# Two-layer hybrid backbone: Hyena, SSD, two attentions and gated feed-forward

A Trainium2 kernel in Tile, and a series of changes to it. Each change is traced through the code, then its result is given.

The kernel runs two layers over 768 tokens (512 latent, 256 context); each layer has Hyena, SSD, differential-attention and latent-attention branches, a gated merge, an output projection and a feed-forward part. Most matmul operands are split into a high and a low F32R tile, and such a product is mostly summed from three matmuls in PSUM; the scalar and vector engines drain PSUM and, with GpSimd, do the elementwise work. Most activations live in two rotating pools, `pU` with 39 slots and `pW` with 19, while weights pass through `wpool` with three slots per tag, and gates, spectra and the partial mix are parked in DRAM tiles. The work is written as lists of steps that `stagger`, `zip_steps` and `weave` interleave in emission order. Dependencies between accesses of a tile order the engines, and a tile's slot is handed on when all its accessors are done.

## The inputs

The reference program's inputs, by name, type and shape:

~~~text
x: float32 [1, 512, 1024]
c: float32 [1, 1024]
ctx: float32 [1, 256, 1024]
c_ctx: float32 [1024]
mod_w: float32 [2, 1024, 6144]
mod_b: float32 [2, 6144]
norm_mix_pre: float32 [2, 1024]
norm_mix_post: float32 [2, 1024]
norm_ffn_pre: float32 [2, 1024]
norm_ffn_post: float32 [2, 1024]
w_in: float32 [2, 1024, 9424]
da_lambda: float32 [2, 4, 64]
da_subln: float32 [2, 128]
ssd_conv_w: float32 [2, 5, 1024]
ssd_conv_b: float32 [2, 1024]
ssd_a_log: float32 [2, 2, 8]
ssd_dt_bias: float32 [2, 2, 8]
ssd_d: float32 [2, 8]
ssd_norm: float32 [2, 512]
mla_q_norm: float32 [2, 384]
mla_w_uq: float32 [2, 384, 768]
mla_kv_norm: float32 [2, 256]
mla_w_ukv: float32 [2, 256, 1024]
hy_conv_w: float32 [2, 3, 1536]
hy_conv_b: float32 [2, 1536]
hy_w1: float32 [2, 33, 64]
hy_b1: float32 [2, 64]
hy_freq1: float32 [2, 64]
hy_w2: float32 [2, 64, 64]
hy_b2: float32 [2, 64]
hy_freq2: float32 [2, 64]
hy_w3: float32 [2, 64, 2048]
hy_bias: float32 [2, 2, 512]
w_br_da: float32 [2, 512, 1024]
w_br_ssd: float32 [2, 512, 1024]
w_br_mla: float32 [2, 512, 1024]
w_br_hy: float32 [2, 512, 1024]
w_out: float32 [2, 1024, 1024]
ffn_w1: float32 [2, 1024, 2816]
ffn_w3: float32 [2, 1024, 2816]
ffn_w2: float32 [2, 2816, 1024]
~~~

## The kernel

This version passes the check below. Parts that the changes do not touch are left out, as marked.

~~~python
import math
from contextlib import ExitStack
import numpy as np
import concourse.bass as bass
import concourse.tile as tile
from concourse import mybir
from concourse._compat import with_exitstack
F32 = mybir.dt.float32
F32R = mybir.dt.float32r
I32 = mybir.dt.int32
AF = mybir.ActivationFunctionType
ALU = mybir.AluOpType
AX = mybir.AxisListType.X
PSUM = bass.MemoryType.PSUM
DRAM = bass.MemoryType.DRAM
D = 1024
NLAT = 512
NCTX = 256
T = NLAT + NCTX
NTB = T // 128
NLB = NLAT // 128
EPS = 1e-6
C_DA, C_SSD, C_MLA, C_HY, C_GATE = 0, 1536, 3088, 3792, 5328
FFN = 2816
PC = {}
# ... lines 26 to 30 left out
NPC = _o
TWO_PI = 2.0 * math.pi
# ... lines 33 to 35 left out
MAGIC = 12582912.0
LAT = (0, NLAT)
CTX = (NLAT, T)
@with_exitstack
def tile_hybrid_backbone(ctx: ExitStack, tc: tile.TileContext, a: dict, out: bass.AP, dbg=None, depth=2):
    nc = tc.nc
    V, S, G, PE = nc.vector, nc.scalar, nc.gpsimd, nc.tensor
    const = ctx.enter_context(tc.tile_pool(name="const", bufs=1))
    pers = ctx.enter_context(tc.tile_pool(name="pers", bufs=1))
    wpool = ctx.enter_context(tc.tile_pool(name="wpool", bufs=3))
    pU = ctx.enter_context(tc.tile_pool(name="pU", bufs=39))
    pW = ctx.enter_context(tc.tile_pool(name="pW", bufs=19))
    sm = ctx.enter_context(tc.tile_pool(name="sm", bufs=2))
    psS = ctx.enter_context(tc.tile_pool(name="psS", bufs=3, space=PSUM))
    psA = ctx.enter_context(tc.tile_pool(name="psA", bufs=2, space=PSUM))
    dram = ctx.enter_context(tc.tile_pool(name="dram", bufs=1, space=DRAM))
    def size(shape):
        n = 1
        for d in shape[1:]:
            n *= d
        return n
    def tU(name, shape=(128, T), dt=F32):
        assert size(shape) <= 768, shape
        return pU.tile(list(shape), dt, tag="U", name=name)
    def tW(name, shape=(128, 512), dt=F32):
        assert size(shape) <= 512, shape
        return pW.tile(list(shape), dt, tag="W", name=name)
    def t1(name, shape=(128, 256), dt=F32):
        assert size(shape) <= 256, shape
        return sm.tile(list(shape), dt, tag="s1", name=name, bufs=7)
    def tS(name="pS"):
        return psS.tile([128, 1024], F32, tag="S", name=name)
    def tA(name="pA"):
        return psA.tile([128, 512], F32, tag="A", name=name)
    def f32(ap):
        return ap.bitcast(F32)
    def r32(ap):
        return ap.bitcast(F32R)
    def show(name, ap, sl=None):
        if dbg is not None and name in dbg:
            nc.sync.dma_start(dbg[name] if sl is None else dbg[name][sl], ap)
    def run(steps):
        for s in steps:
            s()
    def weave(main, side):
        main, side = list(main), list(side)
        done = 0
        for i, m in enumerate(main):
            m()
            upto = (i + 1) * len(side) // len(main)
            while done < upto:
                side[done]()
                done += 1
        run(side[done:])
    def zip_steps(x, y):
        out_ = []
        for i in range(max(len(x), len(y))):
            out_ += list(x[i:i + 1]) + list(y[i:i + 1])
        return out_
    def stagger(items, lag=1, order=None):
        items = list(items)
        steps = []
        depth_ = max(len(i) for i in items)
        for t in range(len(items) + (depth_ - 1) * lag):
            for k in order or range(depth_):
                i = t - k * lag
                if 0 <= i < len(items) and k < len(items[i]):
                    steps.append(items[i][k])
        return steps
    cst = const.tile([128, 5, 128], F32, name="cst")
    nc.sync.dma_start(cst, a["cst"])
    ident, tri_f, tri_b, msk_f, msk_b = (cst[:, i, :] for i in range(5))
    ones = const.tile([128, 128], F32, name="ones")
    G.memset(ones, 1.0)
    rope_cell = {}
    ccol = const.tile([128, 8, 2], F32, name="ccol")
    nc.sync.dma_start(ccol, a["ccol"])
    csil = const.tile([128, 8, 2], F32, name="csil")
# ... lines 114 to 116 left out
    c4 = const.tile([128, 8, 4], F32R, name="c4")
    S.copy(c4[:, :, 0:2], csil)
    V.tensor_tensor(c4[:, :, 2:4], csil, f32(c4[:, :, 0:2]), op=ALU.subtract)
    sel = const.tile([4, 2], F32, name="sel")
    nc.sync.dma_start(sel, a["sel"])
    hwt = const.tile([128, 4], F32, name="hwt")
    nc.sync.dma_start(hwt, a["hwt"])
    d_spec = {}
    for l in range(depth):
        d_spec[l, 0] = dram.tile([4, 2, 2, 128, 512], F32, name=f"d_spec{l}_0")
    d_spec[0, 1] = dram.tile([4, 1, 2, 128, 512], F32, name="d_spec0_1")
    d_x = dram.tile([NTB, 128, D], F32, name="d_x")
    d_gate = dram.tile([depth, 2, 2, D], F32, name="d_gate")
    d_act = dram.tile([depth, 2, NTB * 8, 128], F32, name="d_act")
    d_rt = dram.tile([depth, 4 * NTB, 128], F32, name="d_rt")
    d_gt = dram.tile([4, 8, 128, T], F32, name="d_gt")
    d_mix = dram.tile([8, 128, T], F32, name="d_mix")
    def split(hi, lo, src, lo_eng=None):
        S.copy(hi, src)
        (lo_eng or V).tensor_tensor(lo, src, f32(hi), op=ALU.subtract)
    def split_scaled(hi, lo, src, scale):
        S.activation(hi, src, AF.Copy, scale=scale)
        V.scalar_tensor_tensor(lo, src, scale, f32(hi), op0=ALU.mult, op1=ALU.subtract)
    def rstd(ss, n, inv):
        v = sm.tile([128, 24], F32, tag="rs_v", name="rs_v")[:, :n]
        y = sm.tile([128, 24], F32, tag="rs_y", name="rs_y")[:, :n]
        w = sm.tile([128, 24], F32, tag="rs_w", name="rs_w")[:, :n]
# ... lines 144 to 151 left out
    def wload(srcs, nk):
        n = sum(s.shape[1] for s in srcs)
        parts = []
        for k0 in range(0, nk, 4):
            k1 = min(nk, k0 + 4)
            hi = wpool.tile([128, 4, 256], F32R, tag="wh", name="wh")
            lo = wpool.tile([128, 4, 256], F32R, tag="wl", name="wl")
            raw = wpool.tile([128, 4, 256], F32, tag="raw", name="raw")
# ... lines 160 to 168 left out
    def gemm_fm(ps, w, c0, xT, nk, segs):
        for s0, s1 in segs:
            n = 0
            for k in range(nk):
                wh, wl = w(k)
                for wt, xt in ((wh, xT[0][k]), (wh, xT[1][k]), (wl, xT[0][k])):
                    PE.matmul(ps[:, s0:s1], lhsT=wt[:, c0:c0 + 128], rhs=xt[:, s0:s1],
                              start=(n == 0), stop=(n == 3 * nk - 1))
                    n += 1
# ... lines 178 to 188 left out
    def mod_chunk(l, j):
        key = {0: "sh_mix", 1: "sc_mix", 3: "sh_ffn", 4: "sc_ffn"}.get(j)
        c0 = [j * D + q * 256 for q in range(4)]
        cell = {}
        def head(q):
            def go():
                if q == 0 and key:
                    modc[l, key] = pers.tile([128, 8, 2], F32, name=f"mod_{key}_{l}")
                w = wload([a["mod_w"][l][:, c0[q]:c0[q] + 256]], 8)
                ps = tA("ps_mod")
                n = 0
                for k in range(8):
                    for p in range(2):
                        PE.matmul(ps[:4, :256], lhsT=c4[:, k, :], rhs=w(k)[p], start=(n == 0), stop=(n == 15))
                        n += 1
                cell[q] = t1("mrow", (4, 256))
                S.copy(cell[q], ps[:4, :256])
            return go
        def tail(q):
            def go():
                pc = tA("ps_modc")
                PE.matmul(pc[:2, :256], lhsT=sel, rhs=cell[q], start=True, stop=True)
                row = t1("mrow2", (2, 256))
                bias = t1("mbias", (2, 256))
                nc.sync.dma_start(bias, a["mod_b"][l][c0[q]:c0[q] + 256].partition_broadcast(2))
                V.tensor_tensor(row, pc[:2, :256], bias, op=ALU.add)
                cell[q] = row
                if not key:
                    gp = t1("mgp", (2, 256))
                    src = a["norm_mix_post"] if j == 2 else a["norm_ffn_post"]
                    nc.sync.dma_start(gp, src[l][q * 256:(q + 1) * 256].partition_broadcast(2))
                    V.tensor_tensor(row, row, gp, op=ALU.mult)
                    G.dma_start(d_gate[l, j // 3, :, q * 256:(q + 1) * 256], row)
            return go
        def cols(q):
            def go():
                pc = tA("ps_modc")
                for c in range(2):
                    PE.matmul(pc[:, 2 * c:2 * c + 2], lhsT=cell[q][:, c * 128:(c + 1) * 128], rhs=ident[:2, :2],
                              start=True, stop=True)
                V.tensor_copy(modc[l, key][:, 2 * q:2 * q + 2, :], pc[:, 0:4].rearrange("p (a b) -> p a b", b=2))
            return go
        def fin():
            if j in (1, 4):
                nm = PC["mix_pre"] if j == 1 else PC["ffn_pre"]
                V.scalar_tensor_tensor(modc[l, key], modc[l, key], 1.0,
                                       pcol[l][:, nm[0]:nm[1], None].to_broadcast([128, 8, 2]),
                                       op0=ALU.add, op1=ALU.mult)
        return stagger([[head(q), tail(q)] + ([cols(q)] if key else []) for q in range(4)]) + [fin]
# ... lines 238 to 255 left out
    def norm_x(xs, yq):
        ss = sm.tile([128, 2, 2], F32, tag="ssx", name="ssx")
# ... lines 258 to 261 left out
        s2 = sm.tile([128, 2], F32, tag="ssx2", name="ssx2")
# ... lines 263 to 277 left out
    def border_pair(l, kind, p, yq, ssq, gcast, x_src, x_dst, nxt):
        xs = load_x(x_src, p)
        s2 = sm.tile([128, 2], F32, tag="ssx2", name="ssy2")
# ... lines 281 to 291 left out
    def params(l):
        pcol[l] = pers.tile([128, NPC], F32, name=f"pcol{l}")
        nc.sync.dma_start(pcol[l], a["pcol"][l])
    def params2(l):
        lam_init = 0.8 - 0.6 * math.exp(-0.3 * l)
        prow[l] = pers.tile([128, 40], F32, name=f"prow{l}")
# ... lines 298 to 302 left out
        ls = sm.tile([128, 2], F32, tag="lams", name="lams", bufs=1)
        V.tensor_reduce(ls, pr, axis=AX, op=ALU.add)
        S.activation(ls, ls, AF.Exp)
        neglam[l] = pers.tile([128, 1], F32, name=f"neglam{l}")
        V.tensor_tensor(neglam[l], ls[:, 1:2], ls[:, 0:1], op=ALU.subtract)
        V.tensor_scalar(neglam[l], neglam[l], -lam_init, None, op0=ALU.add)
        sub_g[l] = pers.tile([128, 1], F32, name=f"subg{l}")
        V.tensor_scalar(sub_g[l], pcol[l][:, PC["subln"][0]:PC["subln"][1]], 1.0 - lam_init, None, op0=ALU.mult)
        ssd_neg_a[l] = pers.tile([128, 16], F32, name=f"nega{l}")
        S.activation(ssd_neg_a[l], prow[l][:, 16:32], AF.Exp)
        V.tensor_scalar(ssd_neg_a[l], ssd_neg_a[l], -1.0, None, op0=ALU.mult)
        ssd_wh[l] = pers.tile([128, 48], F32, name=f"ssdwh{l}")
# ... lines 315 to 328 left out
    def sin_reduced(dst, arg):
# ... lines 330 to 336 left out
        S.activation(dst, arg, AF.Sin)
    def hy_hidden(l, seq):
        n = NLAT if seq == 0 else NCTX
        hp = t1("hp", (64, 132))
# ... lines 341 to 346 left out
        h1 = tW("hy_h1", (64, 512))[:, :n]
        ps = tA("ps_hid")
        PE.matmul(ps[:64, :n], lhsT=hp[:33, 0:64], rhs=ft[:33, :n], start=True, stop=True)
        V.tensor_scalar(arg, ps[:64, :n], hp[:, 128:129], hp[:, 129:130], op0=ALU.add, op1=ALU.mult)
        sin_reduced(h1, arg)
        ps = tA("ps_hid")
        PE.matmul(ps[:64, :n], lhsT=hp[:, 64:128], rhs=h1, start=True, stop=True)
        V.tensor_scalar(arg, ps[:64, :n], hp[:, 130:131], hp[:, 131:132], op0=ALU.add, op1=ALU.mult)
        sin_reduced(h1, arg)
# ... lines 356 to 359 left out
    def dft(ps, seq, kt, src, nch):
        for par in range(2):
            for cs in range(2):
                o = ps[:, par * 512 + cs * 256:par * 512 + (cs + 1) * 256]
                n = 0
                for c in range(nch):
                    for tp, xp in ((0, 0), (0, 1), (1, 0)):
                        PE.matmul(o, lhsT=tab(seq, par * 2 + cs, tp, c)[:, kt * 128:(kt + 1) * 128],
                                  rhs=src(par, xp, cs, c), start=(n == 0), stop=(n == 3 * nch - 1))
                        n += 1
    def butterfly(d1, d2, ps):
        ev = tW("bf")
        S.copy(ev, ps[:, 0:512])
        V.tensor_tensor(d1, ev, ps[:, 512:1024], op=ALU.add)
        V.tensor_tensor(d2, ev, ps[:, 512:1024], op=ALU.subtract)
    def hy_filter(l, seq):
# ... lines 376 to 378 left out
        def quarter(o, hf):
            st = {}
            def prep():
                c0 = o * 512 + hf * 256
                w3 = tW("w3", (128, 2, 256))
                for r in range(2):
# ... lines 385 to 390 left out
                split(st["wh"], st["wl"], pm)
                st["sq"] = tW("sqacc")
                if (o, hf) == (0, 0):
                    hscale[l, seq] = pers.tile([128, 8], F32, name=f"hscale{l}_{seq}")
            def chunk(par, c):
                def go():
                    i = par * nch + c
                    h = hid[l, seq]
                    ps = tA("ps_filt")
                    PE.matmul(ps, lhsT=h[:, i * 128:(i + 1) * 128], rhs=st["wh"], start=True, stop=False)
                    PE.matmul(ps, lhsT=h[0:64, i * 128:(i + 1) * 128], rhs=st["wl"][0:64], start=False, stop=True)
                    dec = t1("dec")
                    nc.sync.dma_start(dec, a["decL" if seq == 0 else "decC"][:, i, hf * 256:(hf + 1) * 256])
                    pm = tW("pm", (128, 2, 256))
                    V.tensor_tensor(pm, ps.rearrange("p (a b) -> p a b", a=2),
                                    dec[:, None, :].to_broadcast([128, 2, 256]), op=ALU.mult)
                    pmf = pm.rearrange("p a b -> p (a b)")
                    st["f", par, c, 0], st["f", par, c, 1] = tU("pmh", (128, 512), F32R), tU("pml", (128, 512), F32R)
                    split(st["f", par, c, 0], st["f", par, c, 1], pmf)
                    if i == 0:
                        for d in range(2):
                            sl = slice(d * 256, (d + 1) * 256)
                            S.activation(st["sq"][:, sl], pm[:, d], AF.Square, scale=hwt[:, d:d + 1])
                    else:
                        S.activation(pmf, pmf, AF.Square, scale=hwt[:, 2:3])
                        G.tensor_tensor(st["sq"], st["sq"], pmf, op=ALU.add)
                return go
            def norm():
                ps = tA("ps_nrm")
                for ct in range(2):
                    for d in range(2):
                        PE.matmul(ps[:, ct:ct + 1], lhsT=st["sq"][:, d * 256 + ct * 128:d * 256 + (ct + 1) * 128],
                                  rhs=ones[:, 0:1], start=(d == 0), stop=(d == 1))
                ss = sm.tile([128, 2], F32, tag="ssx2", name="hss")
                V.tensor_copy(ss, ps[:, 0:2])
                r = rstd(ss, 2, 1.0)
                V.tensor_scalar(hscale[l, seq][:, o * 4 + hf * 2:o * 4 + hf * 2 + 2], r, 1.0 / n, None, op0=ALU.mult)
            def spec(kt):
                def go():
                    ps = tS("ps_spec")
                    dft(ps, seq, kt, lambda par, part, cs, c: st["f", par, c, part][:, cs * 256:(cs + 1) * 256], nch)
                    g = [tU("spec", (128, 512)) for _ in range(2)]
                    butterfly(g[0], g[1], ps)
                    for i in range(2):
                        G.dma_start(d_spec[l, seq][o * 2 + hf, kt, i], g[i])
                return go
            ch = [chunk(par, c) for par in range(2) for c in range(nch)]
            def first():
                prep()
            def second():
                run(ch)
            def third():
                norm()
                for kt in range(nch):
                    spec(kt)()
            return [first, second, third]
        return stagger([quarter(o, hf) for hf in range(2) for o in range(2)], order=(0, 2, 1))
    def conv_taps(dst, ps, w, b, segs, K):
        h = K // 2
        for s0, s1 in segs:
            S.activation(dst[:, s0:s1], ps[:, s0:s1], AF.Identity, scale=w(h), bias=b)
            n = s1 - s0
            for j in range(K):
                d = j - h
                if d == 0:
                    continue
                lo, hi = s0 + max(0, -d), s0 + min(n, n - d)
                V.scalar_tensor_tensor(dst[:, lo:hi], ps[:, lo + d:hi + d], w(j), dst[:, lo:hi],
                                       op0=ALU.mult, op1=ALU.add)
    def hyena_in(l, hT, hf, st, segs):
        steps = []
        w0, b0 = PC["hy_w"][0], PC["hy_b"][0]
        cell = {}
        def one(i, ct):
            def go():
                if ct == 0:
                    c0 = C_HY + i * 512 + hf * 256
                    cell["w"] = wload([a["w_in"][l][:, c0:c0 + 256]], 8)
                st[i, ct] = tU(f"hy_in{i}")
                ps = tS("ps_hyin")
                gemm_fm(ps, cell["w"], ct * 128, hT, 8, segs)
                gt = i * 4 + hf * 2 + ct
                conv_taps(st[i, ct], ps, lambda j: pcol[l][:, w0 + j * 12 + gt:w0 + j * 12 + gt + 1],
                          pcol[l][:, b0 + gt:b0 + gt + 1], segs, 3)
# ... lines 475 to 477 left out
        return steps
    def hyena_conv(l, hf, st, seqs, oT):
        steps = []
        def ztr(seq, cell):
            def go():
                nch = 2 if seq == 0 else 1
                t0 = 0 if seq == 0 else NLAT
                for par in range(2):
                    cell["z", par, 0] = tW("zh", (128, nch, 256), F32R)
                    cell["z", par, 1] = tW("zl", (128, nch, 256), F32R)
                    ps = tA("ps_ztr")
                    for c in range(nch):
                        for ct in range(2):
                            b = t0 + c * 256 + par
                            o = (c * 2 + ct) * 128
                            PE.transpose(ps[:, o:o + 128], st[0, ct][:, b:b + 255:2], ident)
                    split(cell["z", par, 0].rearrange("p a b -> p (a b)"), cell["z", par, 1].rearrange("p a b -> p (a b)"),
                          ps[:, :nch * 256])
            return go
        def fwd(seq, kt, o, cell):
            def go():
                nch = 2 if seq == 0 else 1
                ps = tS("ps_fwd")
                dft(ps, seq, kt, lambda par, part, cs, c: cell["z", par, part][:, c], nch)
                z = [tW("zsp", (128, 2, 256)) for _ in range(2)]
                butterfly(z[0].rearrange("p a b -> p (a b)"), z[1].rearrange("p a b -> p (a b)"), ps)
                y = []
                for i in range(2):
                    g = tW("gsp", (128, 2, 256))
                    nc.sync.dma_start(g.rearrange("p a b -> p (a b)"), d_spec[l, seq][o * 2 + hf, kt, i])
                    p = tW("ysp", (128, 2, 256))
                    V.tensor_tensor(p, z[i], g[:, 0:1].to_broadcast([128, 2, 256]), op=ALU.mult)
# ... lines 510 to 515 left out
                u = []
                for par in range(2):
                    uh, ul = tW("uh", (128, 2, 256), F32R), tW("ul", (128, 2, 256), F32R)
                    split(uh, ul, z[par])
                    u.append((uh, ul))
                cell["u", kt] = u
            return go
        def inv(seq, kt, cell):
            def go():
                nch = 2 if seq == 0 else 1
                m = nch * 128
                if kt == 0:
                    cell["inv"] = tS("ps_inv")
                for ct in range(2):
                    for par in range(2):
                        n = 0
                        uh, ul = cell["u", kt][par]
                        for cs in range(2):
                            for ut, tp in ((uh, 0), (uh, 1), (ul, 0)):
                                w = 4 + cs if par == 0 else 2 + cs
                                PE.matmul(cell["inv"][:, ct * 512 + par * m:ct * 512 + (par + 1) * m],
                                          lhsT=ut[:, cs, ct * 128:(ct + 1) * 128], rhs=tab(seq, w, tp, kt),
                                          start=(kt == 0 and par == 0 and n == 0),
                                          stop=(kt == nch - 1 and par == 1 and n == 5))
                                n += 1
            return go
        def fin(seq, o, cell):
            def go():
                m = 256 if seq == 0 else 128
                t0 = 0 if seq == 0 else NLAT
                for ct in range(2):
                    z = st[0, ct][:, t0:t0 + 2 * m]
                    gt = o * 4 + hf * 2 + ct
                    b0 = PC["hy_bias"][0]
                    zb = tW("zb")[:, :2 * m]
# ... lines 551 to 568 left out
    def ssd_dt(l, hT, q):
        cell = {}
        for nm in ("ac", "ea", "de", "et", "dt"):
            q[nm] = sm.tile([128, 96], F32, tag="ssd_" + nm, name="ssd_" + nm, bufs=1)
# ... lines 573 to 632 left out
        return [proj, tr, fin]
    def ssd_in(l, hT, g, st, segs):
        cell = {}
        def one(kind, ct):
            def go():
                if ct == 0:
                    if kind == 0:
                        c0 = C_SSD + 512 + g * 256
                        cell["w"] = wload([a["w_in"][l][:, c0:c0 + 256]], 8)
                        st["x"] = [tW("ssd_x", (128, 2, 256)) for _ in range(3)]
                    else:
                        c0 = C_SSD + 1024 + g * 128
                        cell["w"] = wload([a["w_in"][l][:, c0:c0 + 128], a["w_in"][l][:, c0 + 256:c0 + 384]], 8)
                ps = tS("ps_ssdin")
                gemm_fm(ps, cell["w"], ct * 128, hT, 8, segs)
                gt = (g * 2 + ct) if kind == 0 else (4 + g if ct == 0 else 6 + g)
                v = tU("ssd_v")
                conv_taps(v, ps, lambda j: ssd_wh[l][:, j * 8 + gt:j * 8 + gt + 1], ssd_wh[l][:, 40 + gt:41 + gt], segs, 5)
                th = tU("ssd_th")
                S.activation(th, v, AF.Tanh)
                V.scalar_tensor_tensor(v, th, 1.0, v, op0=ALU.add, op1=ALU.mult)
                if kind == 1:
                    nm = "BT" if ct == 0 else "CT"
                    st[nm] = [tU("ssd_" + nm, dt=F32R) for _ in range(2)]
                    split(st[nm][0], st[nm][1], v)
                cell[kind, ct] = v
            return go
        def two(kind, ct):
            def go():
                v = cell[kind, ct]
                if kind == 0 or ct == 0:
                    pt = tS("ps_xtr")
                    for tb in range(NTB):
                        PE.transpose(pt[:, tb * 128:(tb + 1) * 128], v[:, tb * 128:(tb + 1) * 128], ident)
                    pv = pt[:, :T].rearrange("p (a b) -> p a b", b=128)
                    if kind == 0:
                        for i in range(3):
                            S.copy(st["x"][i][:, :, ct * 128:(ct + 1) * 128], pv[:, 2 * i:2 * i + 2])
                    else:
                        st["B"] = [tU("ssd_B", (128, NTB, 128), F32R) for _ in range(2)]
                        split(st["B"][0], st["B"][1], pv)
            return go
        return stagger([[one(kind, ct), two(kind, ct)] for kind in range(2) for ct in range(2)])
    def ssd_scan(l, g, st, q, y, need_ctx):
# ... lines 677 to 685 left out
        def diag(tb):
            def go():
                src = d_act[l].rearrange("d (t h) q -> d t h q", h=8)
                R = []
# ... lines 690 to 706 left out
                M = [tW("ssd_M", (128, 4, 128), F32R) for _ in range(2)]
# ... lines 708 to 725 left out
            def go():
                xw = t1("ssd_xw", (128, 4, 64))
                G.tensor_tensor(xw, xb(tb).rearrange("p (h c) -> p h c", h=4),
                                dev[:, d, tb, h0:h0 + 4, None].to_broadcast(sh3), op=ALU.mult)
                xs = tW("ssd_xws", (128, 2, 256), F32R)
                split(xs[:, 0], xs[:, 1], xw.rearrange("p h c -> p (h c)"))
                cell[tb, d] = xs
# ... lines 733 to 771 left out
        return dg[:k] + zip_steps(dg[k:], os_[:9]) + os_[9:]
    def ssd_z(l, hT, tbs, zs):
        cell = {}
        def one(zh, tb):
# ... lines 776 to 787 left out
    def ssd_finish(l, y, zs, tbs, oT):
        n = len(tbs)
        ss = sm.tile([128, 2, 8], F32, tag="ssd_ss", name="ssd_ss")
        cell = {}
        def gate(zh, tb):
            def go():
                yt, zt = y[zh][tb // 3][:, tb % 3], zs[zh][tb // 3][:, tb % 3]
                V.scalar_tensor_tensor(yt, yt, 0.5, zt, op0=ALU.mult, op1=ALU.mult)
                S.activation(zt, yt, AF.Square, accum_out=ss[:, zh, tb:tb + 1])
# ... lines 797 to 805 left out
            def go():
                ps = tS("ps_ytr")
                for tb in tbs:
                    PE.transpose(ps[:, tb * 128:(tb + 1) * 128],
                                 y[k // 2][tb // 3][:, tb % 3, (k % 2) * 128:(k % 2 + 1) * 128], ident)
                c = PC["ssd_norm"][0] + k
                oT[0][k], oT[1][k] = tU("oT_sh", dt=F32R), tU("oT_sl", dt=F32R)
                split_scaled(oT[0][k][:, :n * 128], oT[1][k][:, :n * 128], ps[:, :n * 128], pcol[l][:, c:c + 1])
# ... lines 814 to 840 left out
    def attn_items(score, tr, pv, pv2, need_ctx):
# ... lines 842 to 850 left out
        return items
    def attn_weave(heads, lag):
        flat = [(h, it) for h, items in enumerate(heads) for it in items]
        lists = [[] for _ in heads]
# ... lines 855 to 908 left out
            def go():
                if tb == 0:
                    c0 = 1024 + pr * 256
                    cell["w"] = wload([a["w_in"][l][:, c0:c0 + 256]], 8)
                    st["v"] = new_v()
                ps = tA("ps_v")
                gemm_tm(ps[:, :256], cell["w"], 256, hT, 8, tb)
                split(st["v"][0][tb // 2][:, tb % 2], st["v"][1][tb // 2][:, tb % 2], ps[:, :256])
            return go
        return [one(tb) for tb in range(NTB)]
    def da_attn(l, h, st, sv, oraw, ss, need_ctx):
        cell = {}
        scale = 64.0 ** -0.5
        def score(qb, keys, chunks):
            def go():
# ... lines 924 to 927 left out
                mx = sm.tile([128, 2], F32, tag="mx", name="mx", bufs=4)
                su = sm.tile([128, 2], F32, tag="sum", name="sum", bufs=4)
# ... lines 930 to 968 left out
            def go():
                sq = cell["sq"]
                pc = tA("ps_oss")
                for i in range(2):
                    PE.matmul(pc[:, i:i + 1], lhsT=sq[:, i * 128:(i + 1) * 128], rhs=ones[:, 0:1], start=True, stop=True)
                c0 = h * NTB + q0 // 128
                V.tensor_copy(ss[:, c0:c0 + 2], pc[:, 0:2])
            return go
        return attn_items(score, tr, pv, pv2, need_ctx)
    def da_finish(l, oraw, ss, oT, n):
# ... lines 979 to 985 left out
        def head(h):
            def go():
                R = tU("da_R")
                G.dma_start(R, d_rt[l, h * NTB:(h + 1) * NTB].rearrange("a b -> (a b)").partition_broadcast(128))
                V.scalar_tensor_tensor(R[:, :n], oraw[h][:, :n], sub_g[l], R[:, :n], op0=ALU.mult, op1=ALU.mult)
                oT[0][h], oT[1][h] = tU("oT_dh", dt=F32R), tU("oT_dl", dt=F32R)
                split(oT[0][h][:, :n], oT[1][h][:, :n], R[:, :n])
            return go
        return [norm] + [head(h) for h in range(4)]
    def mla_in(l, hT, st, need_ctx):
        cell = {}
        W = a["w_in"][l]
        def begin():
# ... lines 999 to 1001 left out
            st["ss"] = sm.tile([128, 3, 8], F32, tag="mla_ss", name="mla_ss", bufs=1)
# ... lines 1003 to 1074 left out
        return steps + [norms] + [tr(0, k) for k in range(3)] + [tr(1, k) for k in range(2)] + [trk]
    def mla_qrope(l, st, tbs):
        cell = {}
        def one(tb):
# ... lines 1079 to 1098 left out
            def go():
                pk = cell.pop(tb)
                pt = tA("ps_qrT")
                for h in range(4):
                    PE.transpose(pt[:, h * 128:(h + 1) * 128], pk[:, h * 128:(h + 1) * 128], ident)
                for h in range(4):
                    S.copy(st["qr"][h][:, tb * 128:(tb + 1) * 128], pt[:, h * 128:(h + 1) * 128])
# ... lines 1106 to 1121 left out
    def mla_kv(l, st, pr):
        cell = {}
        src = a["mla_w_ukv"][l].rearrange("k (h c) -> k h c", h=4)
        def kn(i):
            def go():
                if i == 0:
                    cell["w"] = wload([src[:, pr * 2 + j, 0:128] for j in range(2)], 2)
                st["k", pr * 2 + i] = [tU("mla_kn", dt=F32R) for _ in range(2)]
                ps = tS("ps_kn")
                gemm_fm(ps, cell["w"], i * 128, st["ckvT"], 2, [LAT, CTX])
                kk = st["k", pr * 2 + i]
                split(kk[0], kk[1], ps[:, :T])
            return go
        def vv(tb):
            def go():
                if tb == 0:
                    cell["w"] = wload([src[:, pr * 2 + j, 128:256] for j in range(2)], 2)
                    st["v", pr] = new_v()
                ps = tA("ps_mv")
                gemm_tm(ps[:, :256], cell["w"], 256, st["ckvT"], 2, tb)
                split(st["v", pr][0][tb // 2][:, tb % 2], st["v", pr][1][tb // 2][:, tb % 2], ps[:, :256])
            return go
        return [kn(0), kn(1)] + [vv(tb) for tb in range(NTB)]
    def mla_attn(l, h, st, oT, need_ctx):
        scale = 192.0 ** -0.5
        cell = {}
        def score(qb, keys, chunks):
            def go():
# ... lines 1150 to 1157 left out
                for n, (lt, rt) in enumerate(terms):
                    for s0, s1 in segs:
                        PE.matmul(ps[:, s0 - k0:s1 - k0], lhsT=lt, rhs=rt[:, s0:s1], start=(n == 0), stop=(n == 4))
                mx = sm.tile([128, 2], F32, tag="mx", name="mx", bufs=4)
                V.tensor_reduce(mx[:, 0:1], ps[:, :nk], axis=AX, op=ALU.max)
# ... lines 1163 to 1169 left out
        def tr(qb, chunks):
            def go():
                e = cell.pop(qb)
                if qb % 2 == 0:
                    cell["p", qb // 2] = new_pT(len(chunks))
                pt = tS("ps_pT")
                n = len(chunks)
                for c in range(n):
                    PE.transpose(pt[:, c * 128:(c + 1) * 128], e[:, c * 128:(c + 1) * 128], ident)
                pT_split(cell["p", qb // 2], pt, n, (qb % 2) * 128)
            return go
        def pv(q0, chunks):
            def go():
                if q0 == 0:
                    oT[0][h], oT[1][h] = tU("oT_mh", dt=F32R), tU("oT_ml", dt=F32R)
                po = tA("ps_mo")
                pv_gemm(po, cell.pop(("p", q0 // 256)), st["v", h // 2], (h % 2) * 128, chunks)
                split(oT[0][h][:, q0:q0 + 256], oT[1][h][:, q0:q0 + 256], po[:, :256])
            return go
        return attn_items(score, tr, pv, None, need_ctx)
    def gates(l, b, hT, segs):
        n = segs[-1][1]
        cell = {}
        def one(ft):
            def go():
                if ft % 2 == 0:
                    c0 = C_GATE + b * D + ft * 128
                    cell["w"] = wload([a["w_in"][l][:, c0:c0 + 256]], 8)
                ps = tS("ps_gate")
                gemm_fm(ps, cell["w"], (ft % 2) * 128, hT, 8, segs)
                t = tU("gate")
                S.activation(t[:, :n], ps[:, :n], AF.Tanh, scale=0.5)
                G.dma_start(d_gt[b, ft, :, :n], t[:, :n])
            return go
        return [one(ft) for ft in range(8)]
    def merge(l, b, oT, first, mixT, segs):
        wb = a[("w_br_da", "w_br_ssd", "w_br_mla", "w_br_hy")[b]][l]
        n = segs[-1][1]
        cell = {}
        def one(ft):
            def go():
                if ft % 2 == 0:
                    cell["w"] = wload([wb[:, ft * 128:ft * 128 + 256]], 4)
                g = tU("gate_in")
                nc.sync.dma_start(g[:, :n], d_gt[b, ft, :, :n])
                if not first:
                    m = tU("mix_in")
                    nc.sync.dma_start(m[:, :n], d_mix[ft, :, :n])
                ps = tS("ps_proj")
                gemm_fm(ps, cell["w"], (ft % 2) * 128, oT, 4, segs)
                V.scalar_tensor_tensor(g[:, :n], g[:, :n], 1.0, ps[:, :n], op0=ALU.add, op1=ALU.mult)
                if not first:
                    G.tensor_tensor(g[:, :n], g[:, :n], m[:, :n], op=ALU.add)
                if mixT is None:
                    G.dma_start(d_mix[ft, :, :n], g[:, :n])
                else:
                    mixT[0][ft], mixT[1][ft] = tU("mixTh", dt=F32R), tU("mixTl", dt=F32R)
                    split_scaled(mixT[0][ft][:, :n], mixT[1][ft][:, :n], g[:, :n], 0.5)
            return go
        return [one(ft) for ft in range(8)]
# ... lines 1230 to 1232 left out
    load_tabs(1)
    hy_hidden(0, 0)
    hy_hidden(0, 1)
    hy_hidden(1, 0)
    filt = hy_filter(0, 0) + hy_filter(0, 1)
    weave(mod_chunk(0, 0) + mod_chunk(0, 1), filt[:len(filt) // 2])
    filt = filt[len(filt) // 2:]
    hT = pair_T("h0", 8)
    def first_pair(p):
# ... lines 1242 to 1246 left out
        return [norm, lambda: pre_pair(0, "mix", p, cell["y"], hT)]
    weave(stagger([first_pair(p) for p in range(3)]), filt)
    run(hy_filter(1, 0))
    for l in range(depth):
        params2(l)
    free_mod = mod_chunk(0, 2) + mod_chunk(0, 3) + mod_chunk(0, 4)
    def four():
        return [[None] * 4, [None] * 4]
    for l in range(depth):
        last = l == depth - 1
        need_ctx = not last
        segs = [LAT, CTX] if need_ctx else [LAT]
        ntok = segs[-1][1]
        tbs = list(range(NTB)) if need_ctx else list(range(NLB))
        npair = len(tbs) // 2
        seqs = [0, 1] if need_ctx else [0]
        if l:
            load_tabs(0)
        oT_hy = four()
        st0, st1 = {}, {}
        run(hyena_in(l, hT, 0, st0, segs))
        weave(gates(l, 3, hT, segs), hyena_conv(l, 0, st0, seqs, oT_hy))
        run(hyena_in(l, hT, 1, st1, segs))
        weave(gates(l, 1, hT, segs) + free_mod, hyena_conv(l, 1, st1, seqs, oT_hy))
        free_mod = []
        for k in range(4):
            show(f"oT_hy{l}", f32(oT_hy[0][k][:, :ntok]), (slice(None), k, slice(0, ntok)))
        rope_cell["t"] = tW("rope", (128, 2, NLB, 64))
        nc.sync.dma_start(rope_cell["t"], a["rope"])
        sq = {}
        s0, s1 = {}, {}
        dts = ssd_dt(l, hT, sq)
        dts[0]()
        weave(ssd_in(l, hT, 0, s0, [LAT, CTX]), dts[1:])
        y = [[tU("ssd_y", (128, 3, 256)) for _ in range(2)] for _ in range(2)]
        gda = gates(l, 0, hT, segs)
        weave(merge(l, 3, oT_hy, True, None, segs) + gda[:6], ssd_scan(l, 0, s0, sq, y, need_ctx))
        run(ssd_in(l, hT, 1, s1, [LAT, CTX]))
        zs, sv = [], {}
        sqk = [{} for _ in range(4)]
        weave(ssd_z(l, hT, tbs, zs) + gda[6:] + da_v(l, hT, 0, sv), ssd_scan(l, 1, s1, sq, y, need_ctx))
        oT = four()
        weave(da_qk(l, hT, 0, sqk[0], need_ctx), ssd_finish(l, y, zs, tbs, oT))
        for k in range(4):
            show(f"oT_ssd{l}", f32(oT[0][k][:, :ntok]), (slice(None), k, slice(0, ntok)))
        oraw = [None] * 4
        ss = sm.tile([128, 24], F32, tag="da_ss", name="da_ss", bufs=1)
        V.memset(ss, 1.0)
        sv2 = {}
        heads = attn_weave([da_attn(l, h, sqk[h], sv if h < 2 else sv2, oraw, ss, need_ctx) for h in range(4)], 1)
        gm = gates(l, 2, hT, segs)
        weave(merge(l, 1, oT, False, None, segs), heads[0])
        run(da_qk(l, hT, 1, sqk[1], need_ctx))
        weave(gm, heads[1])
        run(da_v(l, hT, 1, sv2) + da_qk(l, hT, 2, sqk[2], need_ctx))
        sm_ = {}
        mi = mla_in(l, hT, sm_, need_ctx)
        weave(mi[:1 + len(tbs) + NTB], heads[2])
        run(da_qk(l, hT, 3, sqk[3], need_ctx))
        weave(mi[1 + len(tbs) + NTB:], heads[3])
        oT = four()
        weave(mla_qrope(l, sm_, tbs) + mla_q(l, sm_, segs), da_finish(l, oraw, ss, oT, ntok))
        for k in range(4):
            show(f"oT_da{l}", f32(oT[0][k][:, :ntok]), (slice(None), k, slice(0, ntok)))
        oTm = four()
        run(merge(l, 0, oT, False, None, segs))
        run(mla_kv(l, sm_, 0))
        heads = attn_weave([mla_attn(l, h, sm_, oTm, need_ctx) for h in range(4)], 2)
        run(heads[0] + heads[1])
        run(mla_kv(l, sm_, 1))
        run(heads[2] + heads[3])
        oT = oTm
        for k in range(4):
            show(f"oT_mla{l}", f32(oT[0][k][:, :ntok]), (slice(None), k, slice(0, ntok)))
        mixT = [[None] * 8, [None] * 8]
        run(merge(l, 2, oT, False, mixT, segs))
        for k in range(8):
            show(f"mixT{l}", f32(mixT[0][k][:, :ntok]), (slice(None), k, slice(0, ntok)))
        def project_out(w_src, xT, nk, mode, y, ssq):
            cell = {}
            def one(qq, tb):
                def go():
                    if tb == 0:
                        cell["w"] = wload([w_src[:, qq * 256:(qq + 1) * 256]], nk)
                    ps = tA("ps_out")
                    gemm_tm(ps[:, :256], cell["w"], 256, xT, nk, tb)
                    if "first" in mode and tb == 2 * (tb // 2):
                        y[tb // 2][qq] = tW("y", (128, 2, 256))
                    yq = y[tb // 2][qq][:, tb % 2]
# ... lines 1336 to 1341 left out
                return go
            return [one(qq, tb) for qq in range(4) for tb in tbs]
        def borders(kind, y, ssq, nxt, hT):
            first = l == 0 and kind == "mix"
            fin = last and kind == "ffn"
            gate = {}
            def pair(p):
# ... lines 1349 to 1361 left out
        def finish_out(po, bo):
            n = len(tbs)
            run(po[:-n])
            po = po[-n:]
            order = []
            for p in range(npair):
                order += po[2 * p:2 * p + 2]
                order.append(bo[p][0])
                if p and len(bo[p - 1]) > 1:
                    order.append(bo[p - 1][1])
            run(order)
            return bo[-1][1:]
        y = [[None] * 4 for _ in range(3)]
        ssq = [sm.tile([128, 2, 4], F32, tag=f"ssq{p}", name="ssq") for p in range(3)]
        hTn = pair_T("hf", 8)
        tail = finish_out(project_out(a["w_out"][l], mixT, 8, "first last", y, ssq), borders("mix", y, ssq, (l, "ffn"), hTn))
        hT = hTn
        if l == 0:
            weave(mod_chunk(0, 5) + mod_chunk(1, 0) + mod_chunk(1, 1), tail)
        else:
            weave(mod_chunk(l, 5), tail)
        y = [[None] * 4 for _ in range(3)]
        ssq = [sm.tile([128, 2, 4], F32, tag=f"ssq{p}", name="ssq") for p in range(3)]
        parts = [(0, 8), (8, 16), (16, 22)]
        for pi, (f0, f1) in enumerate(parts):
            nf = f1 - f0
            gT = [[None] * nf, [None] * nf]
            for u in range(f0, f1, 2):
                w1 = wload([a["ffn_w1"][l][:, u * 128:u * 128 + 256]], 8)
                s1t = []
                for c in range(2):
                    ps = tS("ps_u1")
                    gemm_fm(ps, w1, c * 128, hT, 8, segs)
                    s1t.append(tU("s1t"))
                    S.activation(s1t[c][:, :ntok], ps[:, :ntok], AF.Silu)
                w3 = wload([a["ffn_w3"][l][:, u * 128:u * 128 + 256]], 8)
                for c in range(2):
                    ps = tS("ps_u3")
                    gemm_fm(ps, w3, c * 128, hT, 8, segs)
                    k = u - f0 + c
                    V.tensor_tensor(s1t[c][:, :ntok], s1t[c][:, :ntok], ps[:, :ntok], op=ALU.mult)
                    gT[0][k], gT[1][k] = tU("gTh", dt=F32R), tU("gTl", dt=F32R)
                    split(gT[0][k][:, :ntok], gT[1][k][:, :ntok], s1t[c][:, :ntok])
            mode = ("first " if pi == 0 else "") + ("last" if pi == len(parts) - 1 else "")
            po = project_out(a["ffn_w2"][l][f0 * 128:f1 * 128], gT, nf, mode, y, ssq)
            if pi < len(parts) - 1:
                run(po)
        if last:
            finish_out(po, borders("ffn", y, ssq, None, None))
        else:
            hT = pair_T(f"h{l + 1}", 8)
            tail = finish_out(po, borders("ffn", y, ssq, (l + 1, "mix"), hT))
            weave(mod_chunk(1, 2) + mod_chunk(1, 3) + mod_chunk(1, 4), tail)
            show(f"x{l}", d_x)
_DRAM_IN = ["mod_w", "mod_b", "norm_mix_post", "norm_ffn_post", "w_in", "mla_w_uq", "mla_w_ukv", "hy_w1", "hy_w2",
# ... lines 1417 to 1464 left out
def _layout(inp):
# ... lines 1466 to 1469 left out
    L = arrays["w_in"].shape[0]
# ... lines 1471 to 1479 left out
def kernel(**inputs):
# ... lines 1481 to 1484 left out
    aps = {n: nc.dram_tensor(f"in_{n}", v.shape, mybir.dt.from_np(v.dtype), kind="ExternalInput").ap()
           for n, v in arrays.items()}
    out = nc.dram_tensor("out_0", (NLAT, D), F32, kind="ExternalOutput").ap()
# ... lines 1488 to 1492 left out
~~~

## The check

Each version is built for the chip and then run in the instruction-level simulator with its race detector on. The run must end, and the outputs must be finite and agree with the reference within bounds. A version can fail by a data race (a PSUM bank conflict among them), a semaphore race, a deadlock, NaN or inf, wrong values, a read of memory that it has not written, or a refusal by the build. The simulator fills memory that was never written with NaN and refuses most reads of bytes that still belong to an earlier tile. Tile gives a tile its slot at its first write; tiles of one tag take their slots in the order in which the code first writes them, while other ready work may be reordered; a deadlock over slots is found when the kernel is built.

## Change 1, to the kernel above

~~~diff
--- before.py
+++ after.py
@@ -1275,9 +1275,7 @@
         nc.sync.dma_start(rope_cell["t"], a["rope"])
         sq = {}
         s0, s1 = {}, {}
-        dts = ssd_dt(l, hT, sq)
-        dts[0]()
-        weave(ssd_in(l, hT, 0, s0, [LAT, CTX]), dts[1:])
+        weave(ssd_in(l, hT, 0, s0, [LAT, CTX]), ssd_dt(l, hT, sq))
         y = [[tU("ssd_y", (128, 3, 256)) for _ in range(2)] for _ in range(2)]
         gda = gates(l, 0, hT, segs)
         weave(merge(l, 3, oT_hy, True, None, segs) + gda[:6], ssd_scan(l, 0, s0, sq, y, need_ctx))
~~~

The `proj` step of `ssd_dt` no longer runs ahead of the weave; all three of its steps are now interleaved with those of `ssd_in` for group 0. Two things are to be checked: whether every `wload` tile in `wpool` has its last reader emitted before a later load needs its slot, and whether the `sq` tiles are complete before `ssd_scan` reads them.

`stagger` emits `ssd_in` as `one(0,0)`, `one(0,1)`, `two(0,0)`, `one(1,0)`, `two(0,1)`, `one(1,1)`, `two(1,0)`, `two(1,1)`. With 3 side and 8 main steps, `upto` becomes 1 at `i` = 2, 2 at `i` = 5 and 3 at `i` = 7. So `proj` follows `two(0,0)` and `tr` follows `one(1,1)`. An eight-piece `wload` takes two of the three `wh` slots. The first load is last read by `one(0,1)`, ahead of `proj`; the second is made by `one(1,0)`, behind `proj`, and last read by `one(1,1)`, ahead of `tr`. No side step falls between a load and its readers. In the kernel above two such loads stand between `proj` and `tr`; here only one does. `wpool` holds.

The `sq` tiles are created when `ssd_dt(l, hT, sq)` is evaluated as an argument, so the dictionary is filled before any step runs. `fin`, the third side step, is emitted at `i` = 7, inside this `weave`. `ssd_scan(l, 0, s0, sq, y, need_ctx)` is built on a later line, so its reads follow every write and the tracked dependencies order them.

Verdict: it passes the check.

Result: the version passed the check.

## Change 2, to the kernel above

~~~diff
--- before.py
+++ after.py
@@ -444,7 +444,7 @@
                 for kt in range(nch):
                     spec(kt)()
             return [first, second, third]
-        return stagger([quarter(o, hf) for hf in range(2) for o in range(2)], order=(0, 2, 1))
+        return stagger([quarter(o, hf) for hf in range(2) for o in range(2)])
     def conv_taps(dst, ps, w, b, segs, K):
         h = K // 2
         for s0, s1 in segs:
~~~

The `hy_filter` stagger now uses the default order, so each quarter's `second` is emitted before the preceding quarter's `third`. Two things are to be checked: whether `pU` has slots for the `pmh` and `pml` tiles of two quarters beside `hT` and `spec`, and whether each quarter's `sqacc` tile in `pW` keeps its slot until `norm` has read it.

For `seq` 0 a quarter writes two `par` times two `c` chunks, hence eight `pmh`/`pml` tiles. Under order 0, 1, 2, `second` of quarter 1 is emitted before `third` of quarter 0. Sixteen such tiles, sixteen `hT` pieces and four `spec` tiles make 36, and with the ten table tiles and the `hid` tile that `pU` also holds in `run(hy_filter(1, 0))` they make 47, more than 39, so `second` has to wait for the older eight. The older eight need no further `pU` slot to be released: their last readers are the `dft` matmuls into two `ps_spec` tiles, for which `psS` has three slots, while `second` draws its PSUM from `psA`. Those matmuls are ready once quarter 0's chunks are written, and ready work may move ahead. A wait in `second` for a slot therefore ends.

Each quarter has its own `st`, and `sqacc` gets its slot at the `Square` write of chunk 0. Its last reader is the matmul in `norm`, and the slot stays with it until then. Of the printed `pW` tiles two `sqacc` now overlap, beside a `pm`, a `w3` and a `bf`, far below 19. Quarter 1 writes its own `sqacc`, so `norm` of quarter 0 reads its own sums.

Verdict: it passes the check.

Result: the version passed the check.

## Change 3, on top of change 1

~~~diff
--- before.py
+++ after.py
@@ -92,12 +92,12 @@
         for i in range(max(len(x), len(y))):
             out_ += list(x[i:i + 1]) + list(y[i:i + 1])
         return out_
-    def stagger(items, lag=1, order=None):
+    def stagger(items, lag=1):
         items = list(items)
         steps = []
         depth_ = max(len(i) for i in items)
         for t in range(len(items) + (depth_ - 1) * lag):
-            for k in order or range(depth_):
+            for k in range(depth_):
                 i = t - k * lag
                 if 0 <= i < len(items) and k < len(items[i]):
                     steps.append(items[i][k])
@@ -405,7 +405,8 @@
                     V.tensor_tensor(pm, ps.rearrange("p (a b) -> p a b", a=2),
                                     dec[:, None, :].to_broadcast([128, 2, 256]), op=ALU.mult)
                     pmf = pm.rearrange("p a b -> p (a b)")
-                    st["f", par, c, 0], st["f", par, c, 1] = tU("pmh", (128, 512), F32R), tU("pml", (128, 512), F32R)
+                    tile_ = tU if o == 0 and l == 0 else tW
+                    st["f", par, c, 0], st["f", par, c, 1] = tile_("pmh", (128, 512), F32R), tile_("pml", (128, 512), F32R)
                     split(st["f", par, c, 0], st["f", par, c, 1], pmf)
                     if i == 0:
                         for d in range(2):
@@ -429,7 +430,7 @@
                 def go():
                     ps = tS("ps_spec")
                     dft(ps, seq, kt, lambda par, part, cs, c: st["f", par, c, part][:, cs * 256:(cs + 1) * 256], nch)
-                    g = [tU("spec", (128, 512)) for _ in range(2)]
+                    g = [tW("spec") for _ in range(2)]
                     butterfly(g[0], g[1], ps)
                     for i in range(2):
                         G.dma_start(d_spec[l, seq][o * 2 + hf, kt, i], g[i])
@@ -444,7 +445,7 @@
                 for kt in range(nch):
                     spec(kt)()
             return [first, second, third]
-        return stagger([quarter(o, hf) for hf in range(2) for o in range(2)], order=(0, 2, 1))
+        return stagger([quarter(o, hf) for hf in range(2) for o in range(2)])
     def conv_taps(dst, ps, w, b, segs, K):
         h = K // 2
         for s0, s1 in segs:
~~~

The change removes `stagger`'s `order` parameter, so `hy_filter` runs `second` before the previous quarter's `third`, and moves `spec` and some `pmh`/`pml` tiles from `pU` to `pW`. Two things are to be checked: whether `pW`'s 19 slots hold all tiles live across overlapping quarters when `l` is 1, and whether `spec` tiles keep their slots until the `d_spec` stores have read them.

With `l` equal to 1, `tile_` is `tW` for both values of `o`, so a quarter's four chunks put eight tiles in `pW`. `second` of quarter 1 is emitted before `third` of quarter 0. The eight tiles of quarter 0 wait for no later `pW` tile: their last readers are the `dft` matmuls into two `ps_spec` tiles, within `psS`'s three slots, and `second` takes its PSUM from `psA`. Those matmuls are ready once quarter 0's chunks are written, and ready work may move ahead. For a later quarter `psS` also waits for the previous `butterfly`, whose `pW` tiles are emitted before the waiting `second`. A wait in `second` therefore ends with eight slots freed; one quarter's eight, two `sqacc` and one `pm` are 11 of 19. In layer 0 neighbouring quarters alternate `o`, hence pools.

`butterfly` writes `g[0]` and `g[1]`, and `G.dma_start(d_spec[l, seq][o * 2 + hf, kt, i], g[i])` reads each. The store is an accessor of the tile, so the slot is handed on only after it. Two `kt` give four `spec` and two `bf` tiles; with eight chunk tiles and two `sqacc` that is 16 of 19. Each `spec` is 512 elements wide, which `tW` accepts.

Verdict: it passes the check.

Result: the version passed the check.

## Change 4, to the kernel above

~~~diff
--- before.py
+++ after.py
@@ -1264,11 +1264,18 @@
             load_tabs(0)
         oT_hy = four()
         st0, st1 = {}, {}
+        gda = gates(l, 0, hT, segs)
+        if l == 0:
+            fill0, fill1, gda = mod_chunk(0, 2) + mod_chunk(0, 3), mod_chunk(0, 4) + gda[:4], gda[4:]
+        else:
+            hy_hidden(l, 0)
+            gs = gates(l, 1, hT, segs)
+            weave(gates(l, 3, hT, segs), hy_filter(l, 0))
+            fill0, fill1, gda = gs, gda[:4], gda[4:]
         run(hyena_in(l, hT, 0, st0, segs))
-        weave(gates(l, 3, hT, segs), hyena_conv(l, 0, st0, seqs, oT_hy))
+        weave(fill0, hyena_conv(l, 0, st0, seqs, oT_hy))
         run(hyena_in(l, hT, 1, st1, segs))
-        weave(gates(l, 1, hT, segs) + free_mod, hyena_conv(l, 1, st1, seqs, oT_hy))
-        free_mod = []
+        weave(fill1, hyena_conv(l, 1, st1, seqs, oT_hy))
         for k in range(4):
             show(f"oT_hy{l}", f32(oT_hy[0][k][:, :ntok]), (slice(None), k, slice(0, ntok)))
         rope_cell["t"] = tW("rope", (128, 2, NLB, 64))
@@ -1279,8 +1286,7 @@
         dts[0]()
         weave(ssd_in(l, hT, 0, s0, [LAT, CTX]), dts[1:])
         y = [[tU("ssd_y", (128, 3, 256)) for _ in range(2)] for _ in range(2)]
-        gda = gates(l, 0, hT, segs)
-        weave(merge(l, 3, oT_hy, True, None, segs) + gda[:6], ssd_scan(l, 0, s0, sq, y, need_ctx))
+        weave(merge(l, 3, oT_hy, True, None, segs) + gda[:2], ssd_scan(l, 0, s0, sq, y, need_ctx))
         run(ssd_in(l, hT, 1, s1, [LAT, CTX]))
         zs, sv = [], {}
         sqk = [{} for _ in range(4)]
~~~

The change rearranges which gate and modulation steps fill the hyena weaves, and adds `hy_hidden(l, 0)` and `hy_filter(l, 0)` inside the second layer. Two things are to be checked: whether every `d_gt[b, ft]` that `merge` reads was written by `gates` in that same layer, and whether `pU` and `pW` have slots for the added `hy_filter` beside the live `hT`.

`gates(l, 3, hT, segs)` and `gates(l, 1, hT, segs)` now stand only under `else`, which layer 0 does not take. There `fill0` is `mod_chunk(0, 2) + mod_chunk(0, 3)` and `fill1` is `mod_chunk(0, 4) + gda[:4]`; `mod_chunk` writes `d_gate` and `modc`, and `gda` writes branch 0. Then `merge(l, 3, oT_hy, True, None, segs)` loads `d_gt[b, ft, :, :n]` with `b` = 3, `ft` = 0, `n` = 768: 128 × 768 elements, none written. The simulator supplies NaN for all of them; a chip would read whatever those HBM bytes held.

Two more gaps follow later. `merge(l, 1, ...)` reads branch 1, also unwritten. `gda` now has four steps, `gda[:2]` runs `ft` 4 and 5, and the unchanged `gda[6:]` is empty, so `ft` 6 and 7 of branch 0 are missing. Branch 3 is merged first.

For the added `hy_filter`, the kept order holds one quarter's eight `pmh`/`pml`, four `spec`, sixteen `hT` pieces, a `gate`, the eight table tiles of `load_tabs(0)` and a `hid` tile: 38 of `pU`'s 39. `pW` carries only `sqacc`, `pm`, `w3` and `bf` among the printed tiles. The slots do not decide; the first merge reads NaN.

Verdict: it produces NaN or inf.

Result: the version produced NaN or inf.

~~~text
NonfiniteError: d_gt_105 has 98304 nan elements, 100%
~~~
